# A change to a kernel

A Trainium2 kernel in raw Bass. Each change is traced through the code before it is run; then its result is given, and at the end why.

## The inputs

From the reference program:

~~~python
D_MODEL = 1024
BATCH = 1
SEQ = 256
DEPTH = 1
ATTN_HEADS = 6
ATTN_HEAD_DIM = 64
ATTN_WIDTH = ATTN_HEADS * ATTN_HEAD_DIM
MOBA_BLOCK = 256
MOBA_TOPK = 3
MOBA_QUERY_CHUNK = 64
SSD_HEADS = 6
SSD_HEAD_DIM = 64
SSD_WIDTH = SSD_HEADS * SSD_HEAD_DIM
SSD_GROUPS = 2
SSD_STATE = 128
SSD_CONV = 4
SSD_CHUNK = 128
XBC_WIDTH = SSD_WIDTH + 2 * SSD_GROUPS * SSD_STATE
POOL_WINDOWS = (2, 4, 8, 16)
POOL_GROUPS = len(POOL_WINDOWS)
POOL_GROUP_DIM = 64
POOL_WIDTH = POOL_GROUPS * POOL_GROUP_DIM
MIX_WIDTH = ATTN_WIDTH + SSD_WIDTH + POOL_WIDTH
IN_PROJ_WIDTH = 3 * ATTN_WIDTH + SSD_WIDTH + XBC_WIDTH + SSD_HEADS + POOL_WIDTH
FFN_HIDDEN = ((8 * D_MODEL // 3 + 255) // 256) * 256
NORM_EPS = 1e-6
NEG_INF = -1e30
CTX_LEN = 256
GRID_W = 64
N_HEADS = 8
HEAD_DIM = 64
D_ATTN = N_HEADS * 2 * HEAD_DIM
D_HYENA = D_MODEL
SHORT_CONV = 3
FILTER_EMB = 33
FILTER_ORDER = 64
DECAY_TARGET = 1e-2
FAST_DECAY_PCT = 0.3
SLOW_DECAY_PCT = 1.5
D_FF = 2816
ROPE_THETA = 10000.0
def setup_inputs(seed=0):
    out = dict(first_inputs(seed))
    for name, value in second_inputs(seed + 1).items():
        if name != "x":
            out[name + "_2"] = value
    return out
def setup_inputs(seed=0):
    import zlib
    import numpy as np
    out = dict(_drawn_inputs(seed))
    spreads = {}
    factors = {'conv_b': 3.688,
     'b_ada_2': 3.528,
     'norm_g_2': 4.758,
     'hy_conv_b_2': 8.0,
     'filt_b1_2': 6.502,
     'filt_b2_2': 5.885,
     'filt_b3_2': 4.794,
     'filt_freq_2': 8.0,
     'lambda_k1_2': 8.0,
     'subln_g_2': 8.0}
    for name, (base, spread) in spreads.items():
        noise = np.random.default_rng([zlib.crc32(name.encode()), seed]).standard_normal(out[name].shape)
        drawn = base * np.exp(spread * noise) if base else spread * noise
        out[name] = jnp.asarray(drawn.astype(out[name].dtype))
    for name, factor in factors.items():
        out[name] = (out[name] * factor).astype(out[name].dtype)
    return out
~~~

## The kernel

This version passes the check below. Parts that the changes do not touch are left out, as marked.

~~~python
from contextlib import ExitStack
import numpy as np
import concourse.bass as bass
from concourse import mybir
F32 = mybir.dt.float32
F32R = mybir.dt.float32r
ALU = mybir.AluOpType
ACT = mybir.ActivationFunctionType
AX = mybir.AxisListType
P = 128
D = 1024
KD = D // P
T = 256
FH = 2816
KH = FH // P
RAW = 5
HL = 3
# ... lines 18 to 97 left out
TURNS = {
# ... lines 99 to 120 left out
SHIFT3 = 126
NORMED3 = 14
OUT_PARTS = ((0, 0, 512), (0, 512, 512), (1, 0, 512), (1, 512, 256), (1, 768, 256))
PIECES = ((4, 0, 4, 0), (6, 0, 2, 1), (7, 2, 2, 1), (5, 4, 4, 0), (3, 4, 2, 1), (2, 6, 2, 1))
PIECES_OF_PAIR = (2, 3, 5, 6)
# ... lines 126 to 131 left out
def since(kind, m):
    turns = list(TURNS[kind])
    return sum(TURNS[kind][t] for t in turns[:turns.index(m)])
# ... lines 135 to 137 left out
        self.k0, self.first, self.last, self.bank, self.oc = k0, first, last, bank, oc
# ... lines 139 to 155 left out
def plan():
    st = {"in1": stage_slabs("in1", N_IN1 - 1, banks=(0, 1))}
    for x in st["in1"]:
        x.j += 1
        x.bank = IN_BANKS[x.j]
# ... lines 161 to 172 left out
        st[name] = stage_slabs(name, banks=(0, 1))
    for name in ("hy_out", "da_out"):
        st[name] = stage_slabs(name)
    st["o2"] = row_slabs_of("o2", KD)
    st["up3"] = stage_slabs("up3", 2 * KH, cols=T + 2)
    for x in st["up3"][NORMED3:]:
        x.cols = 2 * T
    st["down3"] = row_slabs_of("down3", KH)
    work = []
    for name in ("in1", "out1", "up1", "down1", "up2", "down2"):
# ... lines 183 to 185 left out
    for name in ("k2", "v2") + WOVEN + ("da_out", "o2", "up3", "down3"):
        work += st[name]
    rides = {}
    for n in range(12):
        rides["up1", 3 * n + 5] = [n]
# ... lines 191 to 193 left out
    for j in range(3, 43):
        more = 1 if n < N_BOTH else 2
        rides["up2", j] = list(range(n, n + more))
        n += more
    uses, ring, w = [0] * 8, [], 0
    for s, x in enumerate(work):
# ... lines 200 to 208 left out
        else:
            x.use = uses[x.bank]
# ... lines 211 to 216 left out
def build(nc, d, out):
    st, work, ring = plan()
    with ExitStack() as ctx:
        def keep(name, shape, dt=F32):
            return ctx.enter_context(nc.sbuf_tensor(name, shape, dt))
        def place(at, name, shape, dt=F32):
            with ExitStack() as held:
                if at:
                    held.enter_context(nc.sbuf_tensor(f"below_{name}", [P, at // 4], F32))
                return held.enter_context(nc.sbuf_tensor(name, shape, dt))
        names = {}
        def sem(name):
            if name not in names:
                names[name] = ctx.enter_context(nc.semaphore(name))
            return names[name]
        KB = 1024
        xin = place(0, "xin", [P, KD, T])
        xr = keep("xr", [P, 2, D])
        ctxT = place(0, "ctxT", [P, KD, T])
        ut = place(0, "ut", [P, KD, T])
        xc = keep("xc", [P, 2, D])
        con = keep("con", [P, NCON])
        par = keep("par", [P, NPAR - FIRST])
        mod = keep("mod", [P, 9 * KD, 2])
        gmod = keep("gmod", [P, 9, KD])
        small = keep("small", [P, 256])
        cols8 = keep("cols8", [P, 4, KD])
        idle = keep("idle", [P, 16])
        gain_mem = nc.dram_tensor("gain_mem", (6 * KD, P), F32).ap()
        ygc1 = place(0, "ygc1", [P, 512])
        rinv = keep("rinv", [P, T])
        rtmp = keep("rtmp", [P, T])
        raw = keep("raw", [P, RAW, D])
        hi = keep("hi", [P, HL, D], F32R)
# ... lines 251 to 260 stand in the diff
        vtok = place(29 * KB, "vtok", [P, 2, 384])
        prob = place(32 * KB, "prob", [P, 2, 2, 384])
        pT = place(38 * KB, "pT", [P, 2, 2, 384])
        rcount = place(44 * KB, "rcount_s", [P, 2, T])
        poolw = place(46 * KB, "poolw", [P, 2, P])
        seg = place(47 * KB, "seg", [P, 12, P])
# ... lines 267 to 277 left out
        sq = place(84 * KB, "sq", [P, KD, T])
# ... lines 279 to 282 left out
        H = place(0, "H", [P, 2, KH, 2, T], F32R)
        sg = place(88 * KB, "sg", [P, 2, 2 * T])
        cvec = place(92 * KB, "cvec", [P, KD, T])
        sqc = place(44 * KB, "sqc", [P, KD, T])
# ... lines 287 to 290 left out
        ric = place(66 * KB, "ric", [P, T])
# ... lines 292 to 324 left out
        parts3 = place(52 * KB, "parts3", [P, 2, KD, T], F32R)
# ... lines 326 to 339 left out
        def yg_piece(tt, half):
            if tt < 2:
                return ygx[:, tt, 512 * half:512 * half + 512]
# ... lines 343 to 345 left out
        ps = ctx.enter_context(nc.psum_tensor("ps", [P, 8, 512], F32))
# ... lines 347 to 356 left out
        bank_free = [sem(f"bank_free{b}") for b in range(BANKS)]
        block = ctx.enter_context(nc.Block())
        PAIRS = {"up1": 0, "up2": KH, "up3": 2 * KH}
        STREAMS = ("x", "c")
        def hidden(x, q, half):
            return H[:, :, q, half, :] if x.name == "up2" else H[:, 0, q, half, :]
        def streams(ap):
            return ap.rearrange("p (s n) -> p s n", s=2)
        def gate_tile(x, q):
# ... lines 366 to 371 stand in the diff
            q = {"pre2": 0, "mod2": 3, "pre3": 6}[m[:4]]
            s = 1 if m[-1] == "c" else 0
            return mod[:, 8 * q + k, s:s + 1]
        def gain_of(m, k):
            row = ["pre2x", "pre2c", "post2x", "post2c", "mod2x", "mod2c", "post_mix2", "pre3",
                   "post3"].index(m)
# ... lines 378 to 405 left out
        def _(pool):
            pool.memset(wdt[:, :, :], 0.0).then_inc(sem("zeroed"), 1)
            pool.memset(ysq[:, 1:3, :], 0.0).then_inc(sem("zeroed"), 1)
            n = 0
            def step(ins):
                nonlocal n
# ... lines 412 to 424 stand in the diff
            pool.wait_ge(sem("nl"), since("nl", "mix1") + KD)
            pool.wait_ge(sem("sq"), since("sq", "mix1") + KD)
            pool.wait_ge(slab_used, 4)
            pool.dma_start(xr[:, :, :], d["x_rows"]).then_inc(sem("rows_landed"), 16)
            pool.wait_ge(slab_used, 6)
            pool.dma_start(row_ffn[:, :], d["norm_rows"][0:1, :].broadcast_to([P, D])).then_inc(sem("rows_landed"), 16)
# ... lines 431 to 436 left out
            for lvl in range(4):
                w, a, to = 1 << lvl, sums[lvl], sums[lvl + 1]
                if lvl == 2:
                    a = a[:, 1:2, :]
                step(pool.tensor_tensor(to[:, :, w:T], a[:, :, w:T], a[:, :, 0:T - w], ALU.add))
                step(pool.tensor_copy(to[:, :, 0:w], a[:, :, 0:w]))
            for g, s in enumerate((pools[0:64, 0, :], pools[64:128, 2, :], pools[0:64, 4, :],
# ... lines 444 to 446 left out
                pool.tensor_tensor(pools[h0:h0 + 64, tl, :], s, u1[h0:h0 + 64, POOL1 + tl, :],
                                   ALU.subtract).then_inc(sem("pool_in_ready"), 1)
            pool.dma_start(ctxT[:, :, :], d["ctx"]).then_inc(sem("ctx_landed"), 16)
            def times_row(x, b, to, row, m):
                w = slice(b % 2 * 512, b % 2 * 512 + 512)
                pool.wait_ge(bank_free[b], x.uses[b] + 1)
                pool.tensor_tensor(to[:, b // 2, w], xr[:, b // 2, w], row[:, w], ALU.mult)\
                    .then_inc(sem("xg_pool"), 1)
            pool.wait_ge(sem("rows_landed"), 32)
            for b in range(2):
                times_row(st["out1"][-1], b, xgr, row_ffn, "ffn1")
            pool.wait_ge(sem("nl"), since("nl", "ffn1") + TURNS["nl"]["ffn1"])
# ... lines 459 to 465 stand in the diff
                pool.dma_start(gain_mem[rows, :], gain_cols[0:rows.stop - rows.start, :])\
                    .then_inc(sem("gain_rows_landed"), 16)
                pool.wait_ge(sem("gain_rows_landed"), landed)
            gain_out(1, slice(0, KD), 16)
            pool.dma_start(row_pre2[:, :], gain_flat[0:D].unsqueeze(0).broadcast_to([P, D]))\
                .then_inc(sem("gain_rows_landed"), 16)
            pool.wait_ge(sem("xg"), since("xg", "pre2c") + KD)
# ... lines 473 to 494 left out
            pool.wait_ge(slab_used, st["up2"][-1].s + 1)
            pool.wait_ge(sem("hl_done"), 2 * KH)
# ... lines 497 to 514 left out
            for m, k in enumerate((kre, kim)):
                for half in range(2):
# ... lines 517 to 519 left out
                    step(pool.tensor_tensor(odd, even, odd, ALU.subtract))
                    pool.tensor_copy(even, spare).then_inc(sem("kernel_folded"), 1)
                    pool.wait_ge(sem("kernel_folded"), 2 * m + half + 1)
            for x in st["hy_v"]:
                pool.wait_ge(bank_free[x.bank], x.use + 1)
                pool.tensor_tensor(u[:, x.j, :], u[:, x.j, :], cvt[:, x.j % 4, :], ALU.mult)\
                    .then_inc(sem("u_ready"), 1)
            for g in range(4):
# ... lines 528 to 531 left out
                pool.tensor_tensor(halves(proj, ft, half), yt[:, 0:2, :], yt[:, 2:4, :], ALU.subtract)\
# ... lines 533 to 535 left out
                if ft:
                    pool.wait_ge(sem("re_summed"), g + 1)
                    pool.wait_ge(sem("yf_ready"), g + 1)
                    for m, y in enumerate((proj, spec_im)):
# ... lines 540 to 542 left out
                        pool.tensor_tensor(high, low, high, ALU.subtract).then_inc(sem("folded"), 1)
# ... lines 544 to 553 left out
            pool.wait_ge(sem("nl"), since("nl", "pre3") + TURNS["nl"]["pre3"])
            pool.wait_ge(sem("rinv"), since("rinv", "rows2") + TURNS["rinv"]["rows2"])
            for pair in range(4):
                w = slice(2 * pair, 2 * pair + 2)
                step(pool.tensor_tensor(xn3[:, w, :], nh[:, w, x_].bitcast(F32), nl[:, w, x_].bitcast(F32), ALU.add))
                pool.tensor_tensor(xn3[:, w, :], xn3[:, w, :], rinv[:, :].unsqueeze(1).broadcast_to([P, 2, T]),
                                   ALU.mult).then_inc(sem("xg_pool"), 1)
        @block.scalar
        def _(act):
            act.dma_start(first[:, :], d["params"][:, 0:FIRST]).then_inc(sem("par_landed"), 16)
            def split(s):
                if s >= len(work):
                    return
                x = work[s]
                r, h, n = x.g % RAW, s % HL, x.kt * P
                act.wait_ge(raw_landed[r], 16 * (x.g // RAW) + 16)
                if s >= HL:
                    act.wait_ge(slab_used, s - HL + 1)
                act.activation(hi[:, h, 0:n], raw[:, r, 0:n], ACT.Copy).then_inc(hi_done, 1)
            def prime(n, func):
                act.activation(idle[:, n:n + 1], cc("one"), func)
            def got(x):
# ... lines 576 to 597 stand in the diff
                        split(x.s + HL)
                    act.wait_ge(slab_used, x.s + 1)
                    if q >= 2:
                        act.wait_ge(sem("hl_done"), base + q - 1)
                    act.activation(sg[:, q % 2, 0:x.cols], got(x), ACT.Silu)\
                       .then_inc(bank_free[x.bank], 1)
                    if q:
                        split(x.s + HL)
                else:
                    split(x.s + HL)
                    act.wait_ge(bank_free[x.bank], x.use + 1)
                    act.activation(hidden(x, q, 0), gate_tile(x, q), ACT.Copy).then_inc(sem("hh_done"), 1)
            def feed(name):
                prime(1, ACT.Silu)
                for x in st[name]:
                    up(x)
                    if name == "up3" and 4 <= x.j < 4 + KD:
                        k = x.j - 4
                        act.wait_ge(sem("xg_pool"), 6 + k // 2 + 1)
                        act.activation(parts3[:, 0, k, :], xn3[:, k, :], ACT.Identity, bias=shift_of("pre3", k))\
                           .then_inc(sem("nh"), 1)
            def rounded(m, src, k, cols):
                act.wait_ge(sem("xg"), since("xg", m) + k + 1)
                act.activation(nh[:, k, cols], src[:, k, :], ACT.Identity, bias=shift_of(m, k)).then_inc(sem("nh"), 1)
            def row_square(m, n, col, src, to=None):
                if n >= (2 if to is None else 1):
                    act.wait_ge(sem("sq"), since("sq", m) + n - (1 if to is None else 0))
                act.activation(squares[:, n % 2, :] if to is None else to, src, ACT.Square,
                               accum_out=small[:, col:col + 1]).then_inc(sem("sq"), 1)
            def row_root(m, n, parts, squared, col, part, to):
                act.wait_ge(sem("acc"), since("acc", m) + parts)
                act.wait_ge(sem("sq"), since("sq", m) + squared)
                act.activation(small[:, to:to + 1], small[:, col:col + 1], ACT.Sqrt,
                               scale=1.0 / D, bias=small[:, part:part + 1]).then_inc(sem("root"), 1)
# ... lines 632 to 636 left out
            def pieces_rounded(m, between):
                if m == "pre3":
                    act.wait_ge(slab_used, st["o2"][-1].s + 1)
                    act.activation(nh[:, :, T:T + 2], mod[:, 6 * KD:7 * KD, 0:1].broadcast_to([P, KD, 2]), ACT.Copy)\
                       .then_inc(sem("nh"), 1)
# ... lines 642 to 645 left out
                       .then_inc(sem("nh"), 1)
                    if between and n == 1:
                        between()
            def square(m, k, src, scale=1.0):
                act.activation(sq[:, k, :], src, ACT.Square, scale=scale).then_inc(sem("sq"), 1)
            def root(m, to=None, src=None, bias="eps"):
                act.wait_ge(sem("stat"), since("stat", m) + TURNS["stat"][m])
                act.activation(rtmp[:, :] if to is None else to, ps[:, STAT, 0:T] if src is None else src,
                               ACT.Sqrt, scale=1.0 / D, bias=cc(bias)).then_inc(sem("root"), 1)
# ... lines 655 to 657 left out
            for k in range(KD):
# ... lines 659 to 661 left out
                   .then_inc(sem("nh"), 1)
                if k == 3:
# ... lines 664 to 666 left out
                    act.activation(hi[:, 0, 0:512], raw[:, 0, 0:512], ACT.Copy).then_inc(sem("hi_half"), 1)
                    act.activation(hi[:, 0, 512:D], raw[:, 0, 512:D], ACT.Copy).then_inc(hi_done, 1)
# ... lines 669 to 675 left out
            def exps(t):
                for qt, (a, b) in enumerate(((0, 128), (128, 384))):
                    act.wait_ge(sem("nmax_ready"), 2 * t + qt + 1)
                    for h in range(2):
                        o = 4 * t + 2 * qt + h
                        act.activation(prob[:, t % 2, h, a:b], prob[:, t % 2, h, a:b], ACT.Exp,
                                       bias=small[:, 2 + o:3 + o], accum_out=small[:, 14 + o:15 + o])\
# ... lines 683 to 694 left out
            for x in st["in1"]:
# ... lines 696 to 763 left out
                if p == 17:
                    act.wait_ge(sem("ystat_ready"), 1)
                    act.activation(yroot[:, :, :], streams(ps[:, 5, :]), ACT.Sqrt, scale=1.0 / 192,
                                   bias=cc("eps")).then_inc(sem("root_ready"), 1)
# ... lines 768 to 808 left out
            for x in st["up1"]:
# ... lines 810 to 815 left out
                if 20 <= x.j < 36 and x.j % 2 == 0:
                    k = (x.j - 20) // 2
                    act.activation(sqc[:, k, :], ctxT[:, k, :], ACT.Square).then_inc(sem("sq"), 1)
# ... lines 819 to 860 left out
            for k in range(KD):
                act.wait_ge(sem("piece_made"), since("piece_made", "pre2x") + k // 2 + 1)
                act.activation(nh[:, k, x_], ps[:, 4 + k // 2, k % 2 * T:k % 2 * T + T], ACT.Identity,
                               bias=shift_of("pre2x", k)).then_inc(sem("nh"), 1)
            for tt in range(2):
                row_root("pre2x", 2 + tt, 3 + tt, 4 * tt + 3, SQX + 2 * tt + 1, PARTX + 2 + tt, ROOTX + 2 + tt)
            for b in range(4):
                act.wait_ge(sem("rinv"), since("rinv", "pre2x") + 3 + b // 2)
# ... lines 869 to 883 left out
            def normed_rows(tt, to):
                act.wait_ge(sem("rinv"), since("rinv", "post2") + NORMS2.index((1, tt)) + 1)
# ... lines 886 to 888 left out
            def operand_pair(m, n, pairs, bank, cols):
                k0, gap = pairs[n]
                act.wait_ge(sem("piece_made"), since("piece_made", m) + n + 1)
                for j in range(2):
                    k = k0 + gap * j
                    act.activation(xv[:, k, :], ps[:, bank, j * T:j * T + T], ACT.Identity, scale=gain_of(m, k),
                                   bias=shift_of(m, k)).then_inc(sem("xg"), 1)
                act.wait_ge(sem("xg"), since("xg", m) + 2 * n + 2)
                act.activation(nh[:, k0:k0 + gap + 1:gap, cols], xv[:, k0:k0 + gap + 1:gap, :], ACT.Copy)\
                   .then_inc(sem("nh"), 1)
# ... lines 899 to 1019 left out
            for name in WOVEN:
                for x in st[name]:
# ... lines 1022 to 1049 left out
                    if p in (32, 33):
                        o = KD * (p - 32)
                        for y in st["gate_hy" if p == 32 else "gate_da"][-2:]:
                            act.wait_ge(bank_free[y.bank], y.use + 1)
# ... lines 1054 to 1058 left out
                    if p == 34:
                        act.wait_ge(sem("oss_ready"), 2 * HEADS2)
                        act.activation(small[:, 208:224], small[:, 192:208], ACT.Sqrt, scale=1.0 / P,
                                       bias=cc("eps")).then_inc(sem("root_ready"), 1)
# ... lines 1063 to 1088 left out
            pieces_rounded("pre3", None)
# ... lines 1090 to 1095 left out
            feed("up3")
# ... lines 1097 to 1109 left out
        def _(dve):
# ... lines 1111 to 1131 left out
            def split(s):
                if s >= len(work):
                    return
                x = work[s]
                for m, g in x.chunks:
                    modulation(m, g)
                r, h, w = x.g % RAW, s % HL, x.kt * P
                dve.wait_ge(hi_done, s + 1)
                dve.tensor_tensor(lo[:, h, 0:w], raw[:, r, 0:w], hi[:, h, 0:w].bitcast(F32),
                                  ALU.subtract).then_inc(lo_done, 1)
            def got(x):
                return ps[:, x.bank, 0:x.cols]
            def up(x):
                q, base = x.j // 2, PAIRS[x.name]
                if x.name != "up2" and x.j == 0:
                    split(x.s + HL)
                    dve.wait_ge(sem("stat"), since("stat", {"up1": "ffn1", "up3": "pre3"}[x.name]) + 1)
# ... lines 1149 to 1167 stand in the diff
                    return
                if x.name != "up2" and x.j % 2 == 0:
                    dve.wait_ge(slab_used, x.s + 1)
                    if x.name == "up3":
                        step(dve.tensor_copy(small[:, SHIFT3 + q % 2:SHIFT3 + q % 2 + 1], ps[:, x.bank, T:T + 1]))
                    dve.tensor_tensor(sg[:, q % 2, 0:T], ps[:, x.bank, x_], rinv[:, :], ALU.mult)\
                       .then_inc(bank_free[x.bank], 1)
                if x.name == "up3" and x.j % 2:
                    dve.wait_ge(slab_used, x.s + 1)
                    t, b = sg[:, q % 2, T:2 * T], small[:, SHIFT3 + 2 + q % 2:SHIFT3 + 3 + q % 2]
                    step(dve.tensor_copy(b, ps[:, x.bank, T:T + 1]))
                    k = step(dve.tensor_tensor(t, ps[:, x.bank, x_], rinv[:, :], ALU.mult))
                    after(k)
                    dve.wait_ge(sem("gate_open"), KH + q + 1)
                    dve.scalar_tensor_tensor(sg[:, q % 2, x_], t, b, sg[:, q % 2, x_], ALU.add, ALU.mult)\
# ... lines 1183 to 1192 stand in the diff
                if x.name == "up2" or x.j:
                    split(x.s + HL)
                if x.j % 2:
                    dve.wait_ge(sem("hh_done"), base + q + 1)
                    dve.tensor_tensor(hidden(x, q, 1), gate_tile(x, q), hidden(x, q, 0).bitcast(F32),
                                      ALU.subtract).then_inc(sem("hl_done"), 1)
            def reciprocal(m, to, src):
                dve.wait_ge(sem("root"), since("root", m) + 1)
                dve.reciprocal(to, src).then_inc(sem("rinv"), 1)
            def remainder(m, src, k, cols):
                dve.wait_ge(sem("nh"), since("nh", m) + k + 1)
                dve.scalar_tensor_tensor(nl[:, k, cols], src[:, k, :], shift_of(m, k), nh[:, k, cols].bitcast(F32),
                                         ALU.add, ALU.subtract).then_inc(sem("nl"), 1)
            def part(m, col, squared, to):
                dve.wait_ge(sem("sq"), since("sq", m) + squared)
                dve.tensor_scalar(small[:, to:to + 1], small[:, col:col + 1], 1.0 / D, EPS,
                                  ALU.mult, ALU.add).then_inc(sem("acc"), 1)
            def row_inverse(m, n, col, to):
                dve.wait_ge(sem("root"), since("root", m) + n + 1)
                dve.reciprocal(small[:, to:to + 1], small[:, col:col + 1]).then_inc(sem("rinv"), 1)
# ... lines 1213 to 1226 left out
            def times_row(x, b, to, row):
                dve.wait_ge(bank_free[b], x.uses[b] + 1)
                dve.tensor_tensor(piece(to, b), piece(xr, b), row[:, b % 2 * 512:b % 2 * 512 + 512], ALU.mult)\
                   .then_inc(sem("xg"), 1)
            def diagonal(m, n, tt, col):
                dve.wait_ge(sem("rinv"), since("rinv", m) + n)
                dve.tensor_scalar(diag[:, tt, :], ident, small[:, col:col + 1], None, ALU.mult)\
                   .then_inc(sem("diag_ready"), 1)
            def piece_remainders(m):
                first = since("nh", m)
                if m == "pre3":
                    first += 1
                    dve.wait_ge(sem("nh"), first)
                    dve.tensor_tensor(nl[:, :, T:T + 2], mod[:, 6 * KD:7 * KD, 0:1].broadcast_to([P, KD, 2]),
                                      nh[:, :, T:T + 2].bitcast(F32), ALU.subtract).then_inc(sem("nl"), 1)
                for n, (bank, k0, kn, tt) in enumerate(PIECES):
                    tk = slice(tt * P, tt * P + P)
                    dve.wait_ge(sem("nh"), first + n + 1)
                    dve.tensor_tensor(nl[:, k0:k0 + kn, tk],
                                      ps[:, bank, 0:kn * P].rearrange("p (k n) -> p k n", k=kn),
                                      nh[:, k0:k0 + kn, tk].bitcast(F32), ALU.subtract).then_inc(sem("nl"), 1)
            def gains(rows):
                for row, q, s, g, kind in rows:
                    k = step(dve.scalar_tensor_tensor(
                        gmod[:, row, :], mod[:, 8 * q:8 * q + 8, s], {"scale": 1.0, "half": 0.5, "gate": 1.0}[kind],
# ... lines 1252 to 1259 left out
            for k in range(KD):
                if k % 4 == 0:
                    dve.wait_ge(sem(f"x_landed{k // 4}"), 16)
                dve.wait_ge(sem("nh"), since("nh", "mix1") + k + 1)
                dve.scalar_tensor_tensor(nl[:, k, x_], xin[:, k, :], pc("norm_mix", k),
                                         nh[:, k, x_].bitcast(F32), ALU.mult, ALU.subtract)\
                   .then_inc(sem("nl"), 1)
                if k == 3:
                    for made, done, w in ((sem("hi_half"), sem("lo_half"), slice(0, 512)),
                                          (hi_done, lo_done, slice(512, D))):
                        dve.wait_ge(made, 1)
                        dve.tensor_tensor(lo[:, 0, w], raw[:, 0, w], hi[:, 0, w].bitcast(F32), ALU.subtract)\
# ... lines 1272 to 1274 left out
            for m in range(1, 4):
                dve.wait_ge(sem("sq"), since("sq", "mix1") + 2 * m + 2)
# ... lines 1277 to 1287 left out
            def take_in(x):
                dve.wait_ge(slab_used, x.s + 1)
                dve.tensor_tensor(u1[:, x.j, :], got(x), rinv[:, :], ALU.mult).then_inc(sem("u1_done"), 1)
# ... lines 1291 to 1329 left out
            def segments(j0, j1):
                for j in range(j0, j1):
                    ch, h = j // 6, j % 6
                    dve.scalar_tensor_tensor(seg[:, j, :], ps[:, (2, 3, 6)[j // 4], (j % 4) * P:(j % 4) * P + P],
                                             small[:, 40 + 6 * ch + h:41 + 6 * ch + h], cc("maskT", P),
                                             ALU.subtract, ALU.add).then_inc(sem("seg_ready"), 1)
            for x in st["in1"]:
# ... lines 1337 to 1351 left out
                if p == 1:
                    split(x.s + HL)
                    reciprocal("mix1", rinv[:, :], rtmp[:, :])
                    dve.wait_ge(sem("rinv"), since("rinv", "mix1") + 1)
# ... lines 1356 to 1440 left out
                if p == 18:
                    for t in range(3):
# ... lines 1443 to 1445 left out
                        dve.tensor_tensor(nl[:, 3 + t, c_], yssd[:, t, :], nh[:, 3 + t, c_].bitcast(F32),
                                          ALU.subtract).then_inc(sem("ymix_lo"), 1)
                if p == 19:
                    dve.wait_ge(sem("pool_hi"), 2)
                    for t in range(2):
                        dve.scalar_tensor_tensor(nl[:, 6 + t, c_], ps[:, 5, t * T:t * T + T],
                                                 pc("pool_scale", t), nh[:, 6 + t, c_].bitcast(F32),
                                                 ALU.mult, ALU.subtract).then_inc(sem("pool_lo"), 1)
# ... lines 1454 to 1498 left out
            for x in st["down1"][:-2]:
# ... lines 1500 to 1502 left out
                if x.j == 6:
# ... lines 1504 to 1510 left out
                    dve.wait_ge(sem("rinv"), since("rinv", "pre2c") + 1)
                if 10 <= x.j < 18:
                    k = x.j - 10
                    dve.scalar_tensor_tensor(xgc[:, k, :], ctxT[:, k, :], gain_of("pre2c", k), ric[:, :],
                                             ALU.mult, ALU.mult).then_inc(sem("xg"), 1)
# ... lines 1516 to 1525 left out
            def both_parts(tt):
                dve.wait_ge(sem("sq"), since("sq", "pre2x") + 4 * tt + 3)
# ... lines 1528 to 1531 left out
                dve.scalar_tensor_tensor(p, t, EPS / D, p, ALU.mult, ALU.add).then_inc(sem("acc"), 1)
            def normed_gain(b):
                dve.wait_ge(sem("rinv"), since("rinv", "pre2x") + b // 2 + 1)
# ... lines 1535 to 1554 left out
            for k in range(KD):
                dve.wait_ge(sem("nh"), since("nh", "pre2x") + (k | 1) + 1)
                dve.scalar_tensor_tensor(nl[:, k, x_], ps[:, 4 + k // 2, k % 2 * T:k % 2 * T + T],
                                         shift_of("pre2x", k), nh[:, k, x_].bitcast(F32), ALU.add, ALU.subtract)\
                   .then_inc(sem("nl"), 1)
# ... lines 1560 to 1590 left out
            def output2(tt, half):
                n = SQUARES2.index((0, tt, half))
                dve.wait_ge(sem("sq"), since("sq", "post2") + n + 1)
# ... lines 1594 to 1596 left out
            def residual2(tt):
                n = NORMS2.index((0, tt))
                row_inverse("post2", n, ROOTY + tt, INVY + tt)
                dve.wait_ge(sem("rinv"), since("rinv", "post2") + n + 1)
# ... lines 1601 to 1609 left out
            def pair_remainder(m, n, pairs, cols):
                k0, gap = pairs[n]
                dve.wait_ge(sem("nh"), since("nh", m) + n + 1)
                dve.tensor_tensor(nl[:, k0:k0 + gap + 1:gap, cols], xv[:, k0:k0 + gap + 1:gap, :],
                                  nh[:, k0:k0 + gap + 1:gap, cols].bitcast(F32), ALU.subtract).then_inc(sem("nl"), 1)
# ... lines 1615 to 1668 left out
            def outer_taps(x, to, k):
# ... lines 1670 to 1674 left out
                dve.scalar_tensor_tensor(to[:, 0:T - 1], ps[:, x.bank, 1:T], pc("hy_w", 48 + j),
                                         to[:, 0:T - 1], ALU.mult, ALU.add).then_inc(bank_free[x.bank], 1)
            def rotated(x):
                base = 0 if x.name == "q2" else 8
# ... lines 1679 to 1686 left out
                dve.wait_ge(sem("rot_part"), base + x.j + 1)
                dve.tensor_tensor(part, part, rope[:, 1, :], ALU.mult).then_inc(sem("rot_sin"), 1)
                dve.wait_ge(sem("rot_sin"), base + x.j + 1)
                to = kT if x.name == "k2" else qT
                dve.wait_ge(bank_free[x.bank], x.use + 1)
                dve.tensor_tensor(to[:, x.j, x_], same, part, ALU.add).then_inc(sem("rot_done"), 1)
# ... lines 1693 to 1789 left out
            for name in WOVEN:
                for x in st[name]:
# ... lines 1792 to 1818 left out
                    if p in (28, 30):
                        w = slice(2 * p - 56, 2 * p - 52)
                        dve.wait_ge(sem("yhy_hi"), 1)
                        dve.tensor_tensor(nl[:, w, c_], x0[:, w, :], nh[:, w, c_].bitcast(F32),
                                          ALU.subtract).then_inc(sem("yhy_lo"), 1)
# ... lines 1824 to 1832 left out
            def t_remainder(j):
                dve.wait_ge(sem("t_hi"), j + 1)
                dve.tensor_tensor(nl[:, j, c_], tT[:, j, :], nh[:, j, c_].bitcast(F32),
                                  ALU.subtract).then_inc(sem("t_lo"), 1)
            dve.wait_ge(sem("gates_ready"), 2)
            for x in st["da_out"]:
# ... lines 1839 to 1841 left out
                dve.wait_ge(bank_free[x.bank], x.use + 1)
                y = st["hy_out"][x.j]
                dve.wait_ge(bank_free[y.bank], y.use + 1)
# ... lines 1845 to 1850 left out
            def gained(m, b, row, squared):
                dve.wait_ge(sem("sq"), since("sq", m) + squared)
                dve.tensor_tensor(piece(yg, b), ps[:, b, :], gain_rows[:, row, b % 2 * 512:b % 2 * 512 + 512],
                                  ALU.mult).then_inc(bank_free[b], 1)
            def added_row(m, b, n, use):
                dve.wait_ge(sem("rinv"), since("rinv", m) + n % 4 + 1)
                dve.wait_ge(bank_free[b], use)
# ... lines 1858 to 1890 left out
            for x in st["up3"]:
                up(x)
                if 5 <= x.j < 5 + KD:
                    k = x.j - 5
                    dve.wait_ge(sem("nh"), since("nh", "norm3") + k + 1)
                    dve.scalar_tensor_tensor(parts3[:, 1, k, :], xn3[:, k, :], shift_of("pre3", k),
                                             parts3[:, 0, k, :].bitcast(F32), ALU.add, ALU.subtract)\
                       .then_inc(sem("nl"), 1)
# ... lines 1899 to 1914 left out
        def _(pe):
            mm = nc.tensor.matmul
            def begin(x):
                pe.wait_ge(lo_done, x.s + 1)
                if x.first and x.use:
                    pe.wait_ge(bank_free[x.bank], x.use)
            def products(x, k, x_hi, x_lo, first, last):
                h, wk, o = x.s % HL, slice(k * P, k * P + P), ps[:, x.bank, 0:x.cols]
# ... lines 1923 to 1927 left out
            def dense(x, cols=x_, ready=None, between=None, order=tuple(range(KD))):
                begin(x)
                for n, k in enumerate(order):
                    if between and n == KD - 1:
                        between()
                    if ready in TURNS["nl"]:
                        if n % 2 == 0:
                            pe.wait_ge(sem("nl"), since("nl", ready) + n // 2 + 1)
# ... lines 1936 to 1939 left out
            def half_product(x, k, cols):
                h, wk, o = x.s % HL, slice(k * P, k * P + P), ps[:, x.bank, cols]
# ... lines 1942 to 1944 left out
            def dense_token_major(x):
                h, c = x.s % HL, x.j % 4
                pe.wait_ge(lo_done, x.s + 1)
                for tt in range(4):
# ... lines 1949 to 1951 left out
                    for k in range(2):
                        wk, kk = slice(k * 512, k * 512 + 512), 2 * c + k
                        mm(ps[:, tt, :], nh[:, kk, tk], hi[:, h, wk], start=kk == 0, stop=False)
                        mm(ps[:, tt, :], nh[:, kk, tk], lo[:, h, wk], start=False, stop=False)
                        m = mm(ps[:, tt, :], nl[:, kk, tk], hi[:, h, wk], start=False, stop=kk == KD - 1)
# ... lines 1957 to 1959 left out
            def bank_products(x, b, operand):
                tt, h, w = b // 2, x.s % HL, slice(b % 2 * 512, b % 2 * 512 + 512)
                x_hi, x_lo = operand(x.k0, tt)
                mm(ps[:, b, :], x_hi, hi[:, h, w], start=x.first, stop=False)
                mm(ps[:, b, :], x_hi, lo[:, h, w], start=False, stop=False)
                return mm(ps[:, b, :], x_lo, hi[:, h, w], start=False, stop=x.last)
            def half_products(x, tt, operand):
                h = x.s % HL
                for j in range(2):
                    x_hi, x_lo = operand(x.k0 + j, tt)
                    w = slice(512 * j, 512 * j + 512)
                    mm(ps[:, tt, :], x_hi, hi[:, h, w], start=x.first and j == 0, stop=False)
                    mm(ps[:, tt, :], x_hi, lo[:, h, w], start=False, stop=False)
                    o = mm(ps[:, tt, :], x_lo, hi[:, h, w], start=False, stop=x.last and j == 1)
                return o
            def row_slab(x, operand, ready=None, put=bank_products, free=None):
# ... lines 1976 to 1978 left out
                for b in range(4):
                    if free:
                        free(b)
                    elif x.first and x.uses[b]:
# ... lines 1983 to 2007 left out
            def normed(cols):
                def operand(k, tt):
                    tk = slice(cols.start + tt * P, cols.start + tt * P + P)
                    return nh[:, k, tk], nl[:, k, tk]
                return operand
            def hidden_ready(name):
                return lambda k: pe.wait_ge(sem("hl_done"), PAIRS[name] + k + 1)
            def turned_rows(m, gains, pooled, tail):
                for n, (bank, k0, kn, tt) in enumerate(PIECES):
                    if m == "pre3" and n < 2:
# ... lines 2018 to 2027 left out
                    o.then_inc(sem("piece_made"), 1)
            def inverse_rows(diags):
                pe.wait_ge(sem("diag_ready"), diags + 2)
                for tt in range(2):
                    o = mm(ps[:, 7, tt * P:tt * P + P], ones, diag[:, tt, :], start=True, stop=True)
                o.then_inc(sem("stat"), 1)
# ... lines 2034 to 2054 stand in the diff
            def gathered(m, acc, o):
                pe.wait_ge(sem("acc"), since("acc", m) + TURNS["acc"][m])
                return mm(o, ones, acc, start=True, stop=TURNS["acc"][m] == 7)
            SUM1 = ps[:, STAT, 0:T]
            def scores(t):
                if t:
# ... lines 2061 to 2108 left out
            def first_slab(x):
# ... lines 2110 to 2112 left out
                for half in range(2):
# ... lines 2114 to 2120 left out
                    for k in range(4 * half, 4 * half + 4):
                        wk = slice(k * P, k * P + P)
                        pe.wait_ge(sem("nl"), since("nl", "mix1") + k + 1)
                        mm(o, hi[:, 0, wk], nh[:, k, x_], start=k == 0, stop=False)
                        mm(o, hi[:, 0, wk], nl[:, k, x_], start=False, stop=False)
# ... lines 2126 to 2129 left out
                    for k in range(4 * half, 4 * half + 4):
                        m = mm(o, lo[:, 0, k * P:k * P + P], nh[:, k, x_], start=False, stop=k == KD - 1)
                m.then_inc(slab_used, 1)
            for x in st["in1"]:
# ... lines 2134 to 2145 left out
                if p == 2:
# ... lines 2147 to 2152 left out
                    mm(SUM1, ones, sq[:, 1, :], start=False, stop=True).then_inc(sem("stat"), 1)
# ... lines 2154 to 2276 left out
            for x in fed(st["up1"], "ffn1"):
                if x.j == 1:
                    inverse_rows(0)
                if x.j == 40:
                    gathered("pre2c", ric[:, :], ps[:, 5, 0:T]).then_inc(sem("stat"), 1)
# ... lines 2282 to 2291 left out
            for x in st["down1"][:-2]:
                row_slab(x, hidden_rows(0), hidden_ready("up1"))
                if x.j in (3, 6, 9):
                    if x.j == 3:
                        pe.wait_ge(sem("root"), since("root", "pre2c") + 1)
# ... lines 2297 to 2312 left out
            pe.wait_ge(sem("nl"), since("nl", "pre2c") + KD)
# ... lines 2314 to 2324 left out
            for n, k in LACED:
                if n == 0:
                    pe.wait_ge(sem("nl"), since("nl", "pre2x") + k + 1)
# ... lines 2328 to 2380 left out
            def hidden_ready2(k):
                pe.wait_ge(sem("hl_done"), PAIRS["up2"] + k + 2)
# ... lines 2383 to 2532 left out
def tiles(v):
    return v.reshape(-1, P).T
def kernel(**inputs):
# ... lines 2536 to 2577 left out
    arrays = dict(
# ... lines 2579 to 2584 left out
        up2=pair_slabs(g["w_ff_in_2"][0, 0]), down2=(g["w_ff_out_2"][0, 0].reshape(KH // 2, 2, P, 2, 512)
                                                     .transpose(3, 0, 2, 1, 4).reshape(KH, P, D)),
        up3=pair_slabs(g["w_ff_in_2"][0, 1]), down3=g["w_ff_out_2"][0, 1].reshape(KH, P, D),
# ... lines 2588 to 2597 left out
~~~

## The check

Each version is built for the chip and then run in the instruction-level simulator with its race detector on. The run must end, and the outputs must be finite and agree with the reference within bounds. A version can fail by a data race, a semaphore race, a deadlock, NaN or inf, wrong values, a read of memory that it has not written, or a refusal by the build. The simulator fills memory that was never written with NaN and refuses most reads of bytes that still belong to an earlier tile.

## Change 1, to the kernel above

~~~diff
--- before.py
+++ after.py
@@ -251,10 +251,10 @@
         lo = keep("lo", [P, HL, D], F32R)
         hsd = place(0, "hsd", [P, 2, 2 * D])
         spec_im = place(0, "spec_im", [P, KD, 2 * T])
-        nl = keep("nl", [P, KD, 2 * T], F32R)
-        proj = place(0, "proj", [P, KD, 2 * T])
-        ygx = place(0, "ygx", [P, 2, D])
-        nh = keep("nh", [P, KD, 2 * T], F32R)
+        proj = place(16 * KB, "proj", [P, KD, 2 * T])
+        ygx = place(16 * KB, "ygx", [P, 2, D])
+        parts = keep("parts", [P, 2, KD, 2 * T], F32R)
+        nl, nh = parts[:, 0], parts[:, 1]
         x_, c_ = slice(0, T), slice(T, 2 * T)
         u1 = place(0, "u1", [P, N_IN1, T])
         cT = place(22 * KB, "cT", [P, 7, T])
@@ -366,6 +366,8 @@
             return streams(sg[:, q % 2, :]) if x.name == "up2" else sg[:, q % 2, 0:T]
         def normed3(x):
             return x.name == "up3" and x.j >= NORMED3
+        def side_by_side(x):
+            return x.name == "up1" or normed3(x)
         def left_of(x):
             return sg[:, x.j // 2 % 2, x.j % 2 * T:x.j % 2 * T + T]
         def shift_of(m, k):
@@ -412,13 +414,12 @@
                 n += 1
                 ins.then_inc(sem("pool_step"), 1)
                 pool.wait_ge(sem("pool_step"), n)
-            def gather(m, tiles, to, per=1):
-                for k in range(1, TURNS["acc"][m] + 1):
-                    pool.wait_ge(sem("sq"), since("sq", m) + per * (k + 1))
-                    if k > 1:
-                        pool.wait_ge(sem("acc"), since("acc", m) + k - 1)
-                    pool.tensor_tensor(to, tiles(0) if k == 1 else to, tiles(k), ALU.add)\
-                        .then_inc(sem("acc"), 1)
+            def gather(m, tiles, to, k, per=1):
+                pool.wait_ge(sem("sq"), since("sq", m) + per * (k + 1))
+                if k > 1:
+                    pool.wait_ge(sem("acc"), since("acc", m) + k - 1)
+                pool.tensor_tensor(to, tiles(0) if k == 1 else to, tiles(k), ALU.add)\
+                    .then_inc(sem("acc"), 1)
             pool.wait_ge(slab_used, 2)
             pool.dma_start(cvec[:, :, :], d["cvec"]).then_inc(sem("c_landed"), 16)
             pool.wait_ge(sem("nh"), since("nh", "mix1") + KD)
@@ -459,7 +460,17 @@
             pool.dma_start(zT[:, :], d["filt_z"]).then_inc(sem("z_landed"), 16)
             pool.wait_ge(sem("rows_landed"), 32)
             pool.dma_start(row_final[:, :], d["norm_rows"][1:2, :].broadcast_to([P, D])).then_inc(sem("rows_landed"), 16)
-            gather("pre2c", lambda k: sqc[:, k, :], ric[:, :])
+            pool.wait_ge(sem("rinv"), since("rinv", "ffn1") + TURNS["rinv"]["ffn1"])
+            for q in range(KH):
+                g = st["up1"][2 * q]
+                gate = sg[:, q % 2, 0:T]
+                pool.wait_ge(bank_free[g.bank], g.use + 1)
+                pool.tensor_tensor(gate, gate, rinv[:, :], ALU.mult).then_inc(sem("gate_scaled"), 1)
+                pool.wait_ge(sem("hh_done"), q + 1)
+                pool.tensor_tensor(hidden(g, q, 1), gate, hidden(g, q, 0).bitcast(F32), ALU.subtract)\
+                    .then_inc(sem("hl_done"), 1)
+                if 11 <= q < 11 + TURNS["acc"]["pre2c"]:
+                    gather("pre2c", lambda k: sqc[:, k, :], ric[:, :], q - 10)
             gain_flat = gain_mem.rearrange("a p -> (a p)")
             def gain_out(n, rows, landed):
                 pool.wait_ge(sem("rows_copied"), n)
@@ -576,22 +587,25 @@
                 return ps[:, x.bank, 0:x.cols]
             def up(x):
                 q, base = x.j // 2, PAIRS[x.name]
-                if normed3(x):
-                    if x.j % 2 == 0:
+                if side_by_side(x):
+                    if x.j % 2 == 0 and base + q > 1:
                         act.wait_ge(sem("hl_done"), base + q - 1)
                     act.wait_ge(slab_used, x.s + 1)
                     act.activation(left_of(x), ps[:, x.bank, 0:T], ACT.Copy).then_inc(sem("left_taken"), 1)
                     split(x.s + HL)
-                    act.wait_ge(bank_free[x.bank], x.use + 1)
+                    if x.name == "up1" and x.j % 2 == 0:
+                        act.wait_ge(sem("gate_scaled"), q + 1)
+                    else:
+                        act.wait_ge(bank_free[x.bank], x.use + 1)
                     if x.j % 2 == 0:
                         act.activation(sg[:, q % 2, 0:T], sg[:, q % 2, 0:T], ACT.Silu).then_inc(sem("gate_open"), 1)
                     else:
                         act.activation(hidden(x, q, 0), gate_tile(x, q), ACT.Copy).then_inc(sem("hh_done"), 1)
-                elif x.name != "up2" and x.j % 2 == 0:
+                elif x.name == "up3" and x.j % 2 == 0:
                     split(x.s + HL)
                     act.wait_ge(bank_free[x.bank], x.use + 1)
                     act.activation(sg[:, q % 2, 0:T], sg[:, q % 2, 0:T], ACT.Silu,
-                                   bias=0.0 if x.name == "up1" else small[:, SHIFT3 + q % 2:SHIFT3 + q % 2 + 1])\
+                                   bias=small[:, SHIFT3 + q % 2:SHIFT3 + q % 2 + 1])\
                        .then_inc(sem("gate_open"), 1)
                 elif x.j % 2 == 0:
                     if not q:
@@ -1149,19 +1163,20 @@
                     dve.tensor_copy(rinv[:, :], ps[:, 7, 0:T]).then_inc(sem("rinv"), 1)
                     m = {"up1": "ffn1", "up3": "rows2"}[x.name]
                     dve.wait_ge(sem("rinv"), since("rinv", m) + TURNS["rinv"][m])
-                if normed3(x):
-                    dve.wait_ge(sem("left_taken"), x.j - NORMED3 + 1)
+                if side_by_side(x):
+                    dve.wait_ge(sem("left_taken"), x.j + 1 if x.name == "up1" else 2 * KH + x.j - NORMED3 + 1)
                     o = dve.tensor_tensor(left_of(x), ps[:, x.bank, T:2 * T], left_of(x), ALU.add)
                     if x.j % 2 == 0:
                         o.then_inc(bank_free[x.bank], 1)
                     else:
                         k = step(o)
-                        dve.wait_ge(sem("gate_open"), KH + q + 1)
+                        dve.wait_ge(sem("gate_open"), (0 if x.name == "up1" else KH) + q + 1)
                         after(k)
                         dve.tensor_tensor(sg[:, q % 2, 0:T], sg[:, q % 2, 0:T], left_of(x), ALU.mult)\
                            .then_inc(bank_free[x.bank], 1)
-                    split(x.s + HL)
-                    if x.j % 2:
+                    if x.j:
+                        split(x.s + HL)
+                    if x.name == "up3" and x.j % 2:
                         dve.wait_ge(sem("hh_done"), base + q + 1)
                         dve.tensor_tensor(hidden(x, q, 1), gate_tile(x, q), hidden(x, q, 0).bitcast(F32),
                                           ALU.subtract).then_inc(sem("hl_done"), 1)
@@ -1183,10 +1198,7 @@
                        .then_inc(bank_free[x.bank], 1)
                 elif x.j % 2:
                     g = st[x.name][x.j - 1]
-                    if x.name == "up1":
-                        dve.wait_ge(sem("gate_open"), q + 1)
-                    else:
-                        dve.wait_ge(bank_free[g.bank], g.use + 1)
+                    dve.wait_ge(bank_free[g.bank], g.use + 1)
                     dve.wait_ge(slab_used, x.s + 1)
                     dve.tensor_tensor(sg[:, q % 2, 0:x.cols], sg[:, q % 2, 0:x.cols], got(x), ALU.mult)\
                        .then_inc(bank_free[x.bank], 1)
@@ -2034,21 +2046,24 @@
             def fed(st_up, m):
                 for x in st_up:
                     begin(x)
-                    if normed3(x):
-                        if x.j == NORMED3:
+                    if side_by_side(x):
+                        if x.j == NORMED3 and x.name == "up3":
                             pe.wait_ge(sem("nl"), since("nl", "norm3") + KD)
                         h = x.s % HL
+                        both, n = (parts3, 0) if x.name == "up3" else (parts, 1)
                         for k in range(KD):
                             wk = slice(k * P, k * P + P)
-                            mm(streams(ps[:, x.bank, :]), hi[:, h, wk], parts3[:, :, k, :], start=k == 0, stop=False)
-                            o = mm(ps[:, x.bank, 0:T], lo[:, h, wk], parts3[:, 0, k, :], start=False,
+                            if x.name == "up1" and x.j == 0 and k % 2 == 0:
+                                pe.wait_ge(sem("nl"), since("nl", m) + PIECES_OF_PAIR[k // 2])
+                            mm(streams(ps[:, x.bank, :]), hi[:, h, wk], both[:, :, k, 0:T], start=k == 0, stop=False)
+                            o = mm(ps[:, x.bank, n * T:n * T + T], lo[:, h, wk], both[:, n, k, 0:T], start=False,
                                    stop=k == KD - 1)
                         o.then_inc(slab_used, 1)
                         yield x
                         continue
                     for k in range(KD):
                         if x.j == 0 and k % 2 == 0:
-                            pe.wait_ge(sem("nl"), since("nl", m) + PIECES_OF_PAIR[k // 2] + (m == "pre3"))
+                            pe.wait_ge(sem("nl"), since("nl", m) + PIECES_OF_PAIR[k // 2] + 1)
                         o = products(x, k, nh[:, k, 0:x.cols], nl[:, k, 0:x.cols], k == 0, k == KD - 1)
                     o.then_inc(slab_used, 1)
                     yield x
~~~

### Trace

1. The diff in order.
 - Layout: `proj` and `ygx` move to offset 16 KB; `nl` and `nh` become `parts[:, 0]` and `parts[:, 1]`.
 - `side_by_side` is true for every up1 slab and for the normed up3 slabs.
 - `gather` on Pool handles one `k` per call.
 - Pool gains a loop over 22 pairs on `sg`, `rinv` and `H`, using `bank_free`, `gate_scaled`, `hh_done` and `hl_done`.
 - Scalar `up`: up1 takes the left half, then waits on `gate_scaled`.
 - Vector `up`: up1 adds the halves and multiplies; its remainder is removed; `left_taken` targets change.
 - PE `fed`: up1 runs a two-stream product from `parts`.

2. Layout. `nl` was 8*512*4 = 16384 bytes, followed by `proj`, `ygx` and `nh` at the next address. `place(16 * KB, ...)` at the old `nl` base gives that same address. `spec_im` stays on `nl`. `parts` takes 32768 bytes, the same as the two tensors, so later placements do not move. `parts[:, 0]` is `[P, KD, 2T]`, and later slices keep the partition in dim 0.

3. PE product. Does each term land in the right columns? `both[:, :, k, 0:T]` is `[P, 2, 256]`: stream 0 is `nl`, stream 1 is `nh`. So hi*nl goes to columns 0:256 and hi*nh to 256:512. With `n = 1`, lo*`both[:, 1, k]` = lo*nh goes to 256:512. The sum of the halves is the old three-product sum. The k=0 start covers all 512 columns, exactly one bank, and the later lo product adds onto set bits. The Trainium skill (PSUM) allows an output of 512 fp32 in one bank.

4. Operand readiness. At j=0 the waits come at k=0,2,4,6 with 2,3,5,6 remainders. Pieces 0 and 1 fill k 0..3 for tt=0 and k 0,1 for tt=1; piece 2 gives k 2,3; pieces 3 and 4 give k 4..7 for tt=0 and k 4,5; piece 5 gives 6,7. Each remainder waits for its `nh`, so both streams exist. The `+ 1` now unconditional is reached only by the unnormed branch, where up3 is the printed user with `pre3`.

5. Could up1 deadlock at the start? Scalar j=0: `base + q > 1` is false, it waits `slab_used`, copies, raises `left_taken` to 1, and splits s+3. Vector j=0 splits s+3 after that, then waits for `stat`. PE issues `inverse_rows(0)` after slab 1, whose operands were split earlier. No part of slab 1 needs Pool. Vector then copies `rinv`, waits `left_taken` 1, adds, and raises `bank_free`. Pool, past its `rinv` wait, scales gate 0 and raises `gate_scaled` to 1; Scalar applies Silu. At j=1 the right half is copied (`left_taken` 2), added, stepped, and multiplied after `gate_open` 1. Scalar writes H hi; `hh_done` 1 releases Pool's remainder. The chain advances.

6. Middle trip, q=11. Scalar needs `hl_done` 10, so pair 9, the previous user of slot 1, is wholly finished. Pool has finished pair 10 on the strength of `hh_done` 11, already issued. Then `gather` k=1 needs two squares, from slabs j=20 and 22; Pool is past `hh_done` 12, raised in slab 23, after slab 22's turn. At q=17, k=7 needs eight squares, the last at j=34. `acc` gets seven increments, before PE's gather at j=40. Last trip q=21: `gate_scaled` 22 and `hl_done` 22. The down1 operand wait for k=21 is exactly 22.

7. Does `sg` race? Left half: Scalar copy, Vector add (`left_taken`), Pool scale (`bank_free`), Silu (`gate_scaled`), Vector multiply (`gate_open`), Scalar copy (`bank_free`), Pool remainder (`hh_done`). Every hand-over is a completion semaphore. Right half: its last reader is the multiply, which Scalar has waited for before reuse. Vector's own add-to-multiply dependency is closed by `step` and `after(k)`, as the skill requires for the vector engine.

8. PSUM conflict between Scalar's read of 0:T and Vector's read of T:2T in one bank? Vector waits `left_taken` of that slab. PE's reuse waits `bank_free`, raised after both reads. The even release comes from the add itself, the odd from the multiply that follows it. No Pool instruction touches PSUM.

9. Counters. Up1 has 44 slabs, so `left_taken` reaches 44 = `2 * KH`; up3 slab 14 asks for 45. `gate_open` stays 22 for up1. `hl_done` is now raised by Pool in up1 and Vector in up2. Down1 consumes 22 before up2 runs, which orders the two sources.

10. Values. Is the value side missing `rinv`? The old line multiplied the gate by raw `got(x)` with no `rinv`; only the Silu input was scaled. The new multiply also leaves it raw, so `H` keeps its meaning. `rinv` is not rewritten in the printed up1 code after j=0.

11. Earlier first write to `sg`. Before, Vector wrote it after `rinv`, hence after `inverse_rows`. Now Scalar writes slot 0's left half after slab 0, and the right half also becomes live. A tensor in 88..92 KB read by late work, such as `diag` in `inverse_rows`, would matter. `sq` spans 84..92 KB but serves mix1. The placements of `diag`, `zT` and `row_final` are left out, so this stays an open risk. Slab 0 itself waits for every ffn1 remainder, which orders the preceding Vector work.

12. Pool's delay. `gain_out(1, ...)` now follows pair 21 instead of the square gather. Its printed consumers belong to pre2x. Pool writes fp32r remainders from SBUF operands; the skill lists SBUF reads and writes as legal for that engine.

13. The riskiest new access is Scalar's copy into `sg` while Pool still holds the older pair; `act.wait_ge(sem("hl_done"), base + q - 1)` closes it. No printed line yields a fault, and the remaining doubt is aliasing of `sg` in unseen placements. The forecast is a pass.

Verdict before the run: it passes the check (chance of passing: 72 in 100).

### Result

The version passed the check. It also gave the right result on a Trainium2 chip.

## Why change 1 passed

A near version read memory that it had not written, or went out of bounds:

~~~text
RuntimeError: Attempt to read data for sbuf tensor H (id: 76) accessed memory that's potentially conflicting with
  - ygx (line 226, 
~~~

From that version to this one:

~~~diff
--- before.py
+++ after.py
@@ -252,8 +252,8 @@
         hsd = place(0, "hsd", [P, 2, 2 * D])
         spec_im = place(0, "spec_im", [P, KD, 2 * T])
+        proj = place(16 * KB, "proj", [P, KD, 2 * T])
+        ygx = place(16 * KB, "ygx", [P, 2, D])
         parts = keep("parts", [P, 2, KD, 2 * T], F32R)
         nl, nh = parts[:, 0], parts[:, 1]
-        proj = place(0, "proj", [P, KD, 2 * T])
-        ygx = place(0, "ygx", [P, 2, D])
         x_, c_ = slice(0, T), slice(T, 2 * T)
         u1 = place(0, "u1", [P, N_IN1, T])
~~~

The change could most easily have broken in the layout. `place` allocates on top of whatever `keep` already holds, so its offset counts from that point. In the kernel before the change, `proj` and `ygx` were placed after `nl` was kept (8 × 512 × 4 = 16384 bytes) and before `nh`, so they shared `nh`'s bytes.

The passing version keeps that address with `ygx = place(16 * KB, "ygx", [P, 2, D])`, written before `parts = keep(...)`. The 8192 bytes of `ygx` and the 16384 of `proj` both fall inside `parts[:, 1]`, which is `nh`.

The near version wrote `place(0, "ygx", ...)` after `parts`. That address lies 32768 bytes above the old `nl` base, exactly where `H = place(0, "H", ...)` starts. `ygx` then covered the first 8192 bytes of `H`. The message names this pair: a read of `H` "potentially conflicting with - ygx". The failing read is likely a second-block down-projection taking `H` after `ygx` was written; the message is cut short and does not name the instruction.

The rule comes from the code's `place` and `keep` order and from the message: bytes that a live tensor still holds for a later read may not be taken over by another name. In the near version `proj` overlapped `H` too, but the printed message does not name it.

The trace in hindsight. Step 2 decided it: `place(16 * KB, ...)` at the old `nl` base "gives that same address", and `parts` takes 32768 bytes, so nothing after it moves. It did not name `H` as the tensor that a wrong base would strike, and step 13 named the `sg` reuse as riskiest. Step 11 left the placement of `diag`, `zT` and `row_final` open because those lines are left out; the pass settles that no overlap there is caught by the simulator, and the chip run gave the right result. Step 12's view of the later `gain_out` users, and the seven `acc` turns in step 6, rest partly on left-out lines.

To carry over. When two kept tensors are merged into one, recompute the base of every relative `place` that stood between or after them, and list which live tensor holds those bytes.
